# A change to a kernel

A Trainium2 kernel in raw Bass. Each change is traced through the code before it is run; then its result is given, and at the end why.

## The inputs

From the reference program:

~~~python
D_MODEL = 1024
BATCH = 1
SEQ = 1024
DEPTH = 1
N_Q_HEADS = 8
N_KV_HEADS = 2
HEAD_DIM = 64
Q_GROUP = N_Q_HEADS // N_KV_HEADS
ATTN_WIDTH = N_Q_HEADS * HEAD_DIM
KV_WIDTH = N_KV_HEADS * HEAD_DIM
WINDOW = 128
BLOCK = 128
N_BUCKETS = 32
MAX_DISTANCE = 128
NEG_INF = -1e30
SSM_WIDTH = D_MODEL // 2
SSM_GROUP = 16
SSM_GROUPS = SSM_WIDTH // SSM_GROUP
SSM_STATE = 64
DT_MIN = 1e-3
DT_MAX = 1e-1
N_BRANCHES = 2
D_FF = 4 * D_MODEL
IN_WIDTH = ATTN_WIDTH + 2 * KV_WIDTH + SSM_WIDTH + N_BRANCHES * D_MODEL
SPLITS = (ATTN_WIDTH, ATTN_WIDTH + KV_WIDTH, ATTN_WIDTH + 2 * KV_WIDTH,
          ATTN_WIDTH + 2 * KV_WIDTH + SSM_WIDTH, ATTN_WIDTH + 2 * KV_WIDTH + SSM_WIDTH + D_MODEL)
RMS_EPS = 1e-6
CHUNK = 128
A_GROUPS = 8
A_WIDTH = 512
A_HEAD = A_WIDTH // A_GROUPS
B_WIDTH = 512
CONV_WIDTH = 3
C_WIDTH = 512
POOL_WINDOWS = (2, 4, 8, 16)
C_GROUP = C_WIDTH // len(POOL_WINDOWS)
IN_TOTAL = 3 * A_WIDTH + 4 * B_WIDTH + 2 * C_WIDTH + 3 * D_MODEL
LN_EPS = 1e-5
def setup_inputs(seed=0):
    out = dict(first_inputs(seed))
    for name, value in second_inputs(seed + 1).items():
        if name != "x":
            out[name + "_2"] = value
    return out
def setup_inputs(seed=0):
    import zlib
    import numpy as np
    out = dict(_drawn_inputs(seed))
    spreads = {}
    factors = {'sinks': 6.553, 'lam_re': 8.0}
    for name, (base, spread) in spreads.items():
        noise = np.random.default_rng([zlib.crc32(name.encode()), seed]).standard_normal(out[name].shape)
        drawn = base * np.exp(spread * noise) if base else spread * noise
        out[name] = __import__('jax').numpy.asarray(drawn.astype(out[name].dtype))
    for name, factor in factors.items():
        out[name] = (out[name] * factor).astype(out[name].dtype)
    return out
~~~

## The kernel

This version passes the check below. Parts that the changes do not touch are left out, as marked.

~~~python
import concourse.bass as bass
from concourse import mybir
from contextlib import ExitStack
import numpy as np
P = 128
SEQ, D = 1024, 1024
KD = D // P
MT = SEQ // P
HALF = SEQ // 2
HEADS, KV, HD = 8, 2, 64
BUCKETS, WINDOW, MAXD = 32, 128, 128
G, C, NS = 32, 16, 64
TAU = 8
CH = SEQ // TAU
PAIRS = G // 2
W4 = 512
KW = W4 // P
FF = 4096
FCH = FF // W4
# ... lines 20 to 151 left out
_last, _turn, _ring = {}, [0, 0, 0, 0, 0, 0, 0, 0], 0
for _n, _load in enumerate(LOADS):
    if _n < 4:
        _slot, PLACE[_load] = _n, None
    elif _load[0] == 3 and _load[2] == (0, 0):
        PLACE[_load] = None
        continue
    else:
        if _load == (5, 0, "hidden"):
            _ring = 0
        _slot = _ring % (8 if _load[0] < 5 else 4)
        _ring += 1
        PLACE[_load] = _slot
    _turn[_slot] += 1
    LANDED_AT[_load] = (_slot, _turn[_slot])
    SLOT_PAST[_load] = _last.get(_slot)
    _last[_slot] = _load
def split_past(load):
    j, c, what = load
    s = STEP[j, c]
    if what == "hidden":
        return 2 * s + 1
    if (j, what) in ((0, (0, 0)), (2, (1, 1))):
        return 2 * s + 4
    return 2 * s + 2
for _fill in seven_fills(RUNS[1], (("X1a", "X1b", "A0a"), ("A1a", "A1b", "X0a"))):
    FILLS.append(_fill)
    _p, _j = _fill[0][1:]
    if _j == 3 and _p == SPACE_AT - 1:
        FILLS += [(("wr", 0), "A0b")]
    if _j in (3, 6) and 0 <= _p - SPACE_AT < 2:
        FILLS += [(("sg", 2 * (_p - SPACE_AT) + _j // 6, h), ("A0b", "X0b")[h]) for h in range(2)]
    if _j == 3 and 0 < _p - POOL_AT <= 4:
        FILLS += [(("pl", _p - POOL_AT - 1, 0), "A0b"), (("pl", _p - POOL_AT - 1, 1), "X0b")]
TAIL = [(n + "p", f) for n in MERGE_ORDER for f in range(8)]
FILLS += [(key, ("X1", "A0", "X0", "A1")[i % 4]) for i, key in enumerate(TAIL)]
LAST_ORDER = [(0, 0), (1, 0)] + [(p, j) for p in range(2) for j in range(1, 7)]
LAST_ORDER += [(p, j) for p in range(2, 4) for j in range(7)]
LAST_BANKS = (("X1a", "A0a", "X1b"), ("A0b", "X0a", "X0b"))
FILLS += [(("L", p, j), LAST_BANKS[p % 2]["abc".index("acabaca"[j])]) for p, j in LAST_ORDER]
LAST_SUMS = {3: (1, (0, 1)), 4: (1, (2, 3)), 9: (2, (0, 1)), 10: (2, (2, 3)), 16: (3, (0, 1)), 17: (3, (2, 3))}
LAST_SCALES = {7: 0, 9: 1, 13: 2, 15: 3, 20: 4, 22: 5, 27: 6}
LAST_QUARTER = {0: (0, 0), 1: (1, 1), 2: (0, 1), 3: (0, 0), 4: (1, 1), 5: (0, 1), 6: (1, 0)}
DONE = {key: n + 1 for n, (key, buf) in enumerate(FILLS)}
BUF = dict(FILLS)
TURN, COUNT = {}, {}
FIRST_HOME = {n: 2 * (RING[k[0]] % 2) for r, n, k in RUNS}
for _key, _buf in FILLS:
    TURN[_key] = COUNT.get(_buf, 0)
    COUNT[_buf] = TURN[_key] + 1
def turns_before(key, buf):
    return sum(1 for k, b in FILLS[:DONE[key] - 1] if b == buf)
RSTD_ORDER = [("x", m) for m in range(MT)] + [(n, m) for m in range(MT) for n in ("wo", "x1")]
for _m in range(MT):
    RSTD_ORDER += [("fo", _m)] + ([("x2", _m - 1)] if _m % 4 else []) + ([("x2", _m)] if _m % 4 == 3 else [])
RSTD_ORDER += [("v2", m) for m in range(MT)]
RSTD_ORDER += [("w3", m) for m in range(MT)]
RSTD = {key: n + 1 for n, key in enumerate(RSTD_ORDER)}
def bucket_rows():
    rows = np.zeros((BUCKETS + 1, ROWLEN), np.float32)
    half = BUCKETS // 2
    for m in range(ROWLEN):
        d = 2 * P - 1 - m
        if not 0 <= d < WINDOW:
            rows[BUCKETS, m] = 1.0
            continue
        b = d
        if d >= half:
            b = min(half + int(np.log(d / half) / np.log(MAXD / half) * (BUCKETS - half)), BUCKETS - 1)
        rows[b, m] = 1.0
    return rows
def hybrid_kernel(nc, io, out):
    f32, f32r = mybir.dt.float32, mybir.dt.float32r
    ALU, ACT, AX = mybir.AluOpType, mybir.ActivationFunctionType, mybir.AxisListType
    KB = 1024
    ctx = ExitStack()
    with ctx:
        arena = ctx.enter_context(nc.sbuf_tensor("arena", [P, 207 * 256], f32))
        ORIGIN = nc.sbuf_base - 207 * KB
        def at(name, shape, kib, dt=f32):
            return nc.alloc_sbuf_tensor_at(name, shape, dt, offset=ORIGIN + int(kib * KB))
        def sem(name):
            return ctx.enter_context(nc.semaphore(name))
        def dram(name, shape):
            return nc.dram_tensor(name, shape, f32, kind="Internal").ap()
        raw = at("raw", [P, 2, KD, 2 * P], 0)
        rawk = at("rawk", [P, 2, KW, W4], 0)
# ... lines 239 to 246 left out
        QC = [at("Q20", [P, 4, SEQ], 100.5, f32r), at("Q21", [P, 4, SEQ], 116.5, f32r)]
        KC = [at("K20", [P, SEQ], 132.5, f32r), at("K21", [P, SEQ], 136.5, f32r)]
        KL = at("KL", [P, SEQ], 202.5, f32r)
        VC = at("VC", [P, MT, KV, 2, HD], 140.5, f32r)
        vtmp = at("vtmp", [P, SEQ], 156.5)
        ust = [at("ust0", [P, SEQ], 168.5), at("ust1", [P, SEQ], 160.5)]
        bsel, rel = at("bsel", [BUCKETS + 1, ROWLEN], 160.5), at("rel", [BUCKETS + 1, HEADS], 162)
        brow = at("brow", [HEADS, ROWLEN], 162.5)
        AOH, AOL = at("AOH", [P, KW, SEQ], 100.5, f32r), at("AOL", [P, KW, SEQ], 116.5, f32r)
# ... lines 256 to 259 left out
        BB = at("BB", [P, 2, PAIRS, C], 34.5)
        Br, Bi = BB[:, 0], BB[:, 1]
        ct = at("ct", [P, 2, 256], 172.5)
        rt = at("rt", [P, 2, PAIRS * CH // 4], 174.5)
        BBr, BBi = at("BBr", [P, PAIRS, 2, C], 174.5), at("BBi", [P, PAIRS, 2, C], 176.5)
        RC, RS = at("RC", [P, PAIRS, CH], 178.5), at("RS", [P, PAIRS, CH], 186.5)
        Bbr, Bbi = at("Bbr", [P, PAIRS, C], 194.5), at("Bbi", [P, PAIRS, C], 195.5)
        CC = at("CC", [P, 2, PAIRS, C], 196.5)
        Cr, nCi = CC[:, 0], CC[:, 1]
        lam = at("lam", [P, 24, PAIRS], 198.5)
        Ar, Ai = at("Ar", [P, TAU + 1, PAIRS], 200), at("Ai", [P, TAU + 1, PAIRS], 200.5625)
        dsk, eye16 = at("dsk", [32, PAIRS], 201.125), at("eye16", [32, C], 201.1875)
        kd = at("kd", [32, PAIRS, C], 201.25)
        FXr, FXi = at("FXr", [P, PAIRS, TAU + 1, C], 34.5), at("FXi", [P, PAIRS, TAU + 1, C], 43.5)
        M1r, M1i = at("M1r", [P, PAIRS, TAU, C], 52.5), at("M1i", [P, PAIRS, TAU, C], 60.5)
        ETr, ETi = at("ETr", [P, PAIRS, P], 52.5), at("ETi", [P, PAIRS, P], 60.5)
        Hr, Hi = at("Hr", [P, PAIRS, CH], 52.5), at("Hi", [P, PAIRS, CH], 60.5)
        U, Lm = at("U", [P, G, CH], 68.5), at("Lm", [P, G, P], 84.5)
        Vr, Vi = at("Vr", [P, PAIRS // 2, CH], 132.5), at("Vi", [P, PAIRS // 2, CH], 136.5)
        Ysb = at("Ysb", [P, 2, 8, CH], 140.5)
        Dk = [at("Dk0", [P, PAIRS // 2, CH], 148.5), at("Dk1", [P, PAIRS // 2, CH], 194.5)]
        gin = [at("gin0", [P, SEQ], 152.5), at("gin1", [P, SEQ], 202.5)]
        Kt = at("Kt", [32, PAIRS, P], 156.5)
        T0, T1 = at("T0", [P, PAIRS // 2, CH], 164.5), at("T1", [P, PAIRS // 2, CH], 168.5)
        Z = at("Z", [P, KW, SEQ], 178.5)
        ZH, ZL = at("ZH", [P, KW, SEQ], 34.5, f32r), at("ZL", [P, KW, SEQ], 50.5, f32r)
        Z2H, Z2L = at("Z2H", [P, KW, SEQ], 66.5, f32r), at("Z2L", [P, KW, SEQ], 82.5, f32r)
        sg1 = at("sg1", [P, 2, SEQ], 186.5)
        Zn = [at("Zn%d" % i, [P, SEQ], o) for i, o in enumerate((156.5, 160.5, 132.5, 136.5))]
        gs = [at("gs%d" % i, [P, SEQ], o) for i, o in enumerate((164.5, 168.5, 194.5, 178.5, 186.5))]
        mi = [at("mi%d" % i, [P, SEQ], o) for i, o in enumerate((172.5, 202.5, 198.5, 182.5, 190.5))]
        XBH, XBL = at("XBH", [P, 2, KD, HALF], 100.5, f32r), at("XBL", [P, 2, KD, HALF], 132.5, f32r)
        WOH = [at("WOH0", [P, KD, W4], 34.5, f32r), at("WOH1", [P, KD, W4], 66.5, f32r)]
        WOL = [at("WOL0", [P, KD, W4], 50.5, f32r), at("WOL1", [P, KD, W4], 82.5, f32r)]
        WOR = at("WOR", [P, KD, W4], 50.5)
# ... lines 295 to 299 left out
        W2H, W2L = at("W2H", [P, 2, KW, W4], 66.5, f32r), at("W2L", [P, 2, KW, W4], 82.5, f32r)
        H2H, H2L = at("H2H", [P, 2, KW, HALF], 34.5, f32r), at("H2L", [P, 2, KW, HALF], 50.5, f32r)
        W2R, H2R = at("W2R", [P, 2, KW, W4], 82.5), at("H2R", [P, 2, KW, HALF], 50.5)
        ring = [at(f"ring{i}", [P, KW, HALF], o) for i, o in enumerate((148.5, 156.5, 116.5, 124.5, 132.5, 140.5, 100.5, 108.5))]
        kept = [at(f"kept{i}", [P, KW, W4], 8 * i) for i in range(CHUNKS)]
# ... lines 305 to 309 left out
        junk_c = at("junk_c", [P, W4], 98.5)
        V2WH = [at("V2WH0", [P, KW, W4], 16, f32r), at("V2WH1", [P, KW, W4], 58.5, f32r)]
        V2WL = [at("V2WL0", [P, KW, W4], 24, f32r), at("V2WL1", [P, KW, W4], 42.5, f32r)]
        V2WR = at("V2WR", [P, KW, W4], 42.5)
        V2, Y = at("V2", [P, MT, W4], 164.5), at("Y", [P, KW, SEQ], 180.5)
        wst = at("wst", [P, 8, P], 196.5)
        lnb = at("lnb", [P, W4], 118.5)
# ... lines 317 to 323 left out
        stage = [at(f"stage{i}", [P, SEQ], 164.5 + 4 * i) for i in range(3)]
        CG = [at(f"CG{h}", [P, SEQ], 116.5 + 4 * h) for h in range(2)]
        PH, YL = at("PH", [P, SEQ], 148.5, f32r), at("YL", [P, KW, SEQ], 180.5, f32r)
        PLH, PLL, PLR = (at(n, [P, KW, P], o, d) for n, o, d in (("PLH", 198.5, f32r), ("PLL", 152.5, f32r),
                                                                 ("PLR", 152.5, f32)))
        BVH = [at("BVH0", [P, 2, SEQ], 116.5, f32r), at("BVH1", [P, 2, SEQ], 148.5, f32r)]
        M = at("M", [P, KD, SEQ], 66.5)
        cvec, CVL, CVH = at("cvec", [P, KW, SEQ], 100.5), at("CVL", [P, KW, SEQ], 100.5, f32r), at("CVH", [P, KW, SEQ], 132.5, f32r)
        avec, AVL, AVH = at("avec", [P, KW, SEQ], 116.5), at("AVL", [P, KW, SEQ], 116.5, f32r), at("AVH", [P, KW, SEQ], 148.5, f32r)
        GC = [at(f"GC{f}", [P, SEQ], 164.5 + 4 * f) for f in range(KD)]
        GA = [at(f"GA{f}", [P, SEQ], (196.5 if f < 2 else 100.5 if f < 4 else 116.5) + 4 * f) for f in range(KD)]
        W3R, W3Q = at("W3R", [P, KD, D], 34.5), at("W3Q", [P, KD, D], 34.5, f32r)
        W3H = {(0, 0): at("W3H00", [P, KW, HALF], 164.5, f32r), (1, 0): at("W3H10", [P, KW, HALF], 188.5, f32r),
               (1, 1): at("W3H11", [P, KW, HALF], 140.5, f32r)}
        OT = [at("OT0", [P, KW, HALF], 172.5), at("OT1", [P, KW, HALF], 180.5), None, at("OT3", [P, KW, HALF], 100.5)]
        OTL = [at("OTL0", [P, KW, HALF], 172.5, f32r), at("OTL1", [P, KW, HALF], 180.5, f32r), None,
               at("OTL3", [P, KW, HALF], 100.5, f32r)]
        OTH = [at(f"OTH{n}", [P, KW, HALF], o, f32r) for n, o in enumerate((196.5, 132.5, 108.5, 116.5))]
        N1, N2, N3, N4 = (at(f"N{n + 1}", [P, KW, P], 156.5 + 2 * n) for n in range(4))
        ost = at("ost", [P, 4, D], 0)
        fgb, junk_d = at("fgb", [P, D], 148.5), at("junk_d", [P, D], 152.5)
        def column(n, at_=[0]):
            at_[0] += n
            return vec[:, at_[0] - n:at_[0]]
        cw, cb, psc, sink = column(CONV * KW), column(KW), column(KW), column(HEADS)
        mx, nm, den, es, rd = [column(8) for _ in range(5)]
        ss0, fr0, ssA, frA, ssB, frB, ssC0, ssC1, frC, ssD, frD, ssE, frE = [column(MT) for _ in range(13)]
        half_neg = column(1)
        group = column(KV)
        bn, ag, lnr = column(6 * MT), column(2 * MT), column(MT)
        lnm, lng = ss0, fr0[:, 0:KW]
        acc = {"A0": ctx.enter_context(nc.psum_tensor("A0", [P, 1024], f32)),
               "A1": ctx.enter_context(nc.psum_tensor("A1", [P, 1024], f32)),
               "X0": ctx.enter_context(nc.psum_tensor("X0", [P, 1024], f32)),
               "X1": ctx.enter_context(nc.psum_tensor("X1", [P, 1024], f32))}
        def psum(key):
            b = BUF[key]
            if len(b) == 2:
                return acc[b][:]
            h = "ab".index(b[2])
# ... lines 364 to 370 stand in the diff
        w_in_s = [sem("w_loaded0"), sem("w_loaded1")]
        w_hi, w_lo, tile_done = sem("w_hi"), sem("w_lo"), sem("tile_done")
        evicted = {b: sem("evicted_" + b) for b in COUNT}
        dchain, pchain, achain = sem("dve_chain"), sem("pool_chain"), sem("act_chain")
        x_in = [sem(f"x{m}_loaded") for m in range(MT)]
        id_in, pre1_in, bs_in, sink_in, vec_in = (sem("identity_loaded"), sem("pre1_loaded"), sem("bucket_rows_loaded"),
                                                  sem("sink_loaded"), sem("vectors_loaded"))
        rstd_made, ln_var = sem("rstd_made"), sem("ln_var")
        sq0, xn0 = sem("x_squared"), sem("x_normed")
        xt_hi, rel_set = sem("xt_hi"), sem("rel_set")
        q_hi, k_hi, v_hi, q_lo = sem("q_hi"), sem("k_hi"), sem("v_hi"), sem("q_lo")
        b_out, b_in = sem("b_stored"), sem("b_loaded")
        u_out, u_in = [sem("u_stored0"), sem("u_stored1")], [sem("u_loaded0"), sem("u_loaded1")]
        ssm_loaded = sem("ssm_loaded")
        dt_ready, angle_ready, trig_ready = sem("dt_ready"), sem("angle_ready"), sem("trig_ready")
        kz_ready, m1_ready = sem("group_k_low"), sem("m1_ready")
        g_out = [sem("gate_stored0"), sem("gate_stored1")]
        s_read, nm_ready, p_ready, pn_ready = sem("s_read"), sem("nm_ready"), sem("p_ready"), sem("p_normalised")
        pt_hi, ao_hi = sem("pt_hi"), sem("ao_hi")
        dk_ready, l_zero, k_copied, l_in = sem("dk_ready"), sem("l_zero"), sem("skip_added"), sem("l_filled")
        h_ready = sem("h_ready")
        gin_in, m_out = [sem("gin0_loaded"), sem("gin1_loaded")], [sem("attn_stored0"), sem("attn_stored1")]
        y_out, z_in = [sem("y_stored0"), sem("y_stored1")], [sem(f"z{b}_loaded") for b in range(KW)]
        z_act, zh_ready, zl_ready = sem("z_act"), sem("zh_ready"), sem("zl_ready")
        glu_mul, z2h, z2l = sem("glu_mul"), sem("z2_hi"), sem("z2_lo")
        merge_in, wo_in = [sem(f"merge{i}_loaded") for i in range(5)], sem("wo_loaded")
        pl_in = sem("pool_weights_loaded")
        m_sum, mh_ready, ml_ready = sem("m_sum"), sem("mh_ready"), sem("ml_ready")
        rows1_in, xr1_in = sem("rows1_loaded"), [sem(f"xr1_{i}_loaded") for i in range(3)]
        sqA, x1_made, x1_out = sem("o_squared"), sem("x1_made"), [sem(f"x1_stored{i}") for i in range(3)]
        sqB, xn1 = sem("x1_squared"), sem("x1_normed")
        hs_ready, out_hi, out_lo = sem("hidden_squared"), sem("out_split_hi"), sem("out_split_lo")
        a_sum, w_sum, step_done = sem("hidden_sum"), sem("out_weights_sum"), sem("out_step")
        rows2_in, sqC, x2_made = sem("rows2_loaded"), sem("f_squared"), sem("x2_made")
        x2_out = [sem(f"x2_{m}_stored") for m in range(MT)]
        sqD, xn2 = sem("x2_squared"), sem("x2_normed")
# ... lines 407 to 429 left out
        def perm(t):
            return t.rearrange("p (h t) -> p t h", t=TAU)
        def unperm(t):
            return t.rearrange("p (t h) -> p t h", t=TAU)
        def in_time(t):
            return t.rearrange("p (h t) -> p h t", t=TAU)
        def by_time(t):
            return t.rearrange("p (t h) -> p h t", t=TAU)
# ... lines 438 to 476 left out
        def pooled_past(p):
            return p - POOL_AT - 1 if 0 < p - POOL_AT <= 4 else None
        def split_at(p):
            return p - SPLIT_AT if p >= SPLIT_AT else None
        def summed_past(eng, t):
            u = t - 3
            if 0 <= u < 32:
                eng.wait_ge(a_sum, 4 * (u // 2) + (4 if u % 2 else 3))
        slot_in = [(merge_in[i], 64 if i < 3 else 32) for i in range(5)] + [(u_in[i], 16) for i in range(2)] + [(g_out[0], 256)]
        sums_out, kept_in = [(m_out[i], 64) for i in range(2)], y_out
        def landed(eng, load):
            if load[0] == 3 and load[2] == (0, 0):
                eng.wait_ge(kept_in[load[1] % 2], 16 * 2 * TAU + 16 * (load[1] // 2 + 1))
                return
            i, n = LANDED_AT[load]
            eng.wait_ge(slot_in[i][0], slot_in[i][1] + 16 * n)
        def sums_stored(eng, q):
            eng.wait_ge(sums_out[q % 2][0], sums_out[q % 2][1] + 16 * (q // 2 + 1))
        def load_home(load):
            j, c, what = load
            if PLACE[load] is not None:
                return ring[PLACE[load]][:]
            if j == 3:
                return kept[c][:]
            return (H2R if what == "hidden" else W2R)[:, j]
        def out_weights(s):
            j, c = STEPS[s]
            return load_home((j, c, WEIGHT_OF[j]))
        def out_hidden(s):
            return load_home(STEPS[s] + ("hidden",))
        def out_homes(s):
            if s == len(STEPS) - 1:
                return ringr[0][:], ringr[2][:], ringr[1][:], ringr[3][:]
            return H2H[:, s % 2], H2L[:, s % 2], W2H[:, s % 2], W2L[:, s % 2]
        def step_past(eng, s):
            j, c = STEPS[s]
            if c == CHUNKS - 1:
# ... lines 514 to 519 stand in the diff
            return slice(P * (m % 4), P * (m % 4 + 1))
        @block.sync
        def _(sp):
            state = [0]
            def panel_free(key):
                p = PANEL_AT[key]
                assert p == state[0]
                state[0] += 1
                if p in PANEL_PAST:
                    sp.wait_ge(w_lo, LAST_OF[PANEL_PAST[p]])
                return SLOT[p]
            def panel(key, src):
                s = panel_free(key)
                dst = raw[:, s, 0:DEPTH_K.get(key[0], KD), :]
                sp.dma_start(dst, src).then_inc(w_in_s[s], 16)
            w1 = io["w_in"].rearrange("o (k p) n -> p (o k) n", p=P)
            w2 = io["w_in_2"].rearrange("o (k p) n -> p (o k) n", p=P)
            xv = io["x"].rearrange("b (m p) d -> p (b m) d", p=P)
            qw = io["w_in"][:, :, 0:512].rearrange("o (k p) (a n) -> a p (o k) n", p=P, a=2)
            for i in range(2):
                for m in range(4 * i, 4 * i + 4):
                    sp.dma_start(xtok[:, m, :], xv[:, m, :]).then_inc(x_in[m], 16)
                    if m == 0:
                        sp.dma_start(pre1[:], bass.AP(io["norm_mix_pre"].tensor, 0, [[0, P], [1, D]])).then_inc(pre1_in, 16)
                s = panel_free(("q", 2 * i))
                for a in range(2):
                    sp.dma_start(raw[:, s, :, a * P:(a + 1) * P], qw[a][:, :, P * i:P * (i + 1)]).then_inc(w_in_s[s], 16)
            with nc.allow_non_contiguous_dma("small parameters"):
                sp.dma_start(lam[:, 0:3, :], io["ssm_rates"]).then_inc(ssm_loaded, 16)
                sp.dma_start(CC[:], io["ssm_c"]).then_inc(ssm_loaded, 16)
                sp.dma_start(BB[:], io["ssm_b"]).then_inc(ssm_loaded, 16)
                sp.dma_start(dsk[:], io["ssm_skip"]).then_inc(ssm_loaded, 16)
                sp.dma_start(eye16[:], io["eye16"]).then_inc(ssm_loaded, 16)
                panel(("kv", 0), w1[:, :, 512:768])
                sp.dma_start(cw.rearrange("p (j t) -> p j t", j=CONV),
                             io["conv_w_2"].rearrange("o j (t p) -> p (o j) t", p=P)).then_inc(vec_in, 16)
                sp.dma_start(cb, io["conv_b_2"].rearrange("o (t p) -> p (o t)", p=P)).then_inc(vec_in, 16)
# ... lines 557 to 562 left out
            G0 = 512 + 2 * P + W4
            ud = u_scr.rearrange("(t c) (g h) -> g c t h", c=C, g=G)
            def u_store(t):
                freed(sp, ("u", t))
                for g in range(8):
                    sp.dma_start(ud[8 * t + g], ust[t % 2][g * C:(g + 1) * C, :].rearrange("c (t h) -> c t h", t=TAU)
# ... lines 569 to 573 left out
                    u_store(1)
                    u_store(2)
                    u_store(3)
                panel(("g", 2 * i), w1[:, :, G0 + 256 * (i % 8):G0 + 256 * (i % 8 + 1)])
            wa = io["w_attn_branch"].rearrange("o (g j d) n -> g d (o j) n", g=KV, d=HD)
            def attn_panel(i):
                s = panel_free(("at", 2 * i))
                for g in range(KV):
                    sp.dma_start(raw[g * HD:(g + 1) * HD, s, 0:4, :], wa[g][:, :, 256 * i:256 * (i + 1)]
                                 ).then_inc(w_in_s[s], 16)
            def gate_in(f):
                if f >= 2:
                    sp.wait_ge(m_out[f % 2], 16 * (f // 2))
                sp.dma_start(gin[f % 2][:], g_scr[f * P:(f + 1) * P, :]).then_inc(gin_in[f % 2], 16)
            attn_panel(0)
            attn_panel(1)
            filled(sp, ("g", 31))
            for n in range(2):
                sp.wait_ge(u_out[n], 16 * 16)
            for h in range(2):
                sp.dma_start(U[:, 16 * h:16 * h + 16, :], u_scr[:, 16 * CH * h:16 * CH * (h + 1)].rearrange(
                    "p (g h) -> p g h", g=16)).then_inc(u_in[h], 16)
            for n in range(2):
                sp.wait_ge(g_out[n], 16 * 16)
            sp.wait_ge(s_read, 16)
            gate_in(0)
            gate_in(1)
            attn_panel(2)
            sp.wait_ge(l_zero, 1)
            sp.wait_ge(k_copied, 1)
            Lv = Lm[:].rearrange("p (a b) m -> p a b m", b=2)
            for t in range(TAU):
                for g2 in range(2):
                    sp.dma_start(Lv[t * C:(t + 1) * C, :, g2, t * C:P], Kt[g2 * C:(g2 + 1) * C, :, 0:P - t * C]
                                 ).then_inc(l_in, 16)
            for f in (2, 3):
                gate_in(f)
# ... lines 611 to 634 stand in the diff
                if f >= 5:
                    sp.wait_ge(ml_ready, f - 4)
                sp.dma_start(gs[f % 5][:], g_scr[(8 + f) * P:(9 + f) * P, :]).then_inc(merge_in[f % 5], 16)
                sp.dma_start(mi[f % 5][:], m_scr[f * P:(f + 1) * P, :]).then_inc(merge_in[f % 5], 16)
            sp.wait_ge(h_ready, 2)
            filled(sp, ("k", 1))
            sp.wait_ge(m_out[0], 64)
            sp.wait_ge(m_out[1], 64)
            wsb = io["w_ssm_branch"].rearrange("o (k p) n -> p (o k) n", p=P)
            wo1 = io["w_out"].rearrange("o (k p) n -> p (o k) n", p=P)
            panel(("sb", 0), wsb[:, :, 0:256])
            merge_load(0)
            merge_load(1)
            panel(("sb", 2), wsb[:, :, 256:512])
            merge_load(2)
            panel(("sb", 4), wsb[:, :, 512:768])
            sp.wait_ge(glu_mul, 4)
            merge_load(3)
            sp.wait_ge(z2l, 4)
            merge_load(4)
            filled(sp, ("gl", 3))
            assert state[0] == PANEL_AT["wo", 0]
            state[0] += 1
            for i in range(2):
                sp.dma_start(WOR[:, :, 256 * i:256 * (i + 1)], wo1[:, :, 256 * i:256 * (i + 1)]).then_inc((wo_in, sink_in)[i], 16)
            panel(("sb", 6), wsb[:, :, 768:1024])
            for f in range(5, 8):
                merge_load(f)
            for i in range(2, 4):
                panel(("wo", i), wo1[:, :, 256 * i:256 * (i + 1)])
            sp.wait_ge(ml_ready, 5)
            sp.dma_start(post1[:], bass.AP(io["norm_mix_post"].tensor, 0, [[0, P], [1, D]])).then_inc(rows1_in, 16)
            sp.dma_start(pre2[:], bass.AP(io["norm_mlp_pre"].tensor, 0, [[0, P], [1, D]])).then_inc(rows1_in, 16)
            for m in range(2):
                sp.dma_start(xr1[m][:], xv[:, m, :]).then_inc(xr1_in[m], 16)
            wf1 = io["w_ff_in"].rearrange("o (k p) n -> p (o k) n", p=P)
            wf2 = io["w_ff_out"].rearrange("o (q t p) n -> t p (o q) n", t=2, p=P)
# ... lines 672 to 685 left out
            def h_store(T):
# ... lines 687 to 691 left out
                else:
                    sp.dma_start(a_scr[0, i], S[:, HALF:SEQ]).then_inc(x1_out[T % 3], 16)
# ... lines 694 to 696 left out
            def out_load(load):
# ... lines 698 to 710 left out
                else:
                    src = wf2[what[0]][:, 4 * c:4 * c + 4, W4 * what[1]:W4 * (what[1] + 1)]
# ... lines 713 to 717 left out
            def kept_load(c):
                if c >= 2:
                    sp.wait_ge(kept_in[c % 2], 16 * 2 * TAU + 16 * (c // 2))
                sp.dma_start(kept[c][:], wf2[0][:, 4 * c:4 * c + 4, 0:W4]).then_inc(kept_in[c % 2], 16)
# ... lines 722 to 767 left out
            sp.dma_start(rawk[:, slot], w2[:, 0:KW, A_V:A_V + W4]).then_inc(w_in_s[slot], 16)
# ... lines 769 to 777 left out
            sp.dma_start(V2WR[:], w2[:, KW:KD, A_V:A_V + W4]).then_inc(v2w_in, 16)
# ... lines 779 to 812 left out
            sp.dma_start(lnb[:], bass.AP(io["ln_b_2"].tensor, 0, [[0, P], [1, W4]])).then_inc(block2_in, 16)
# ... lines 814 to 855 left out
            for f in range(2):
                gate_load("a", f, GA[f][:], z_in[0])
# ... lines 858 to 879 left out
            for i in range(1, 4):
                for f in (2 * i, 2 * i + 1):
                    gate_load("a", f, GA[f][:], z_in[i])
# ... lines 883 to 907 left out
        def _(act):
# ... lines 909 to 1071 left out
            u_copy(3)
            for u, (n, g) in enumerate(UNITS16):
                if u + 1 < 16:
                    group_low(u + 1)
                gate(2 * u)
                filled(act, ("pt", u))
                if u == 0:
                    act.wait_ge(u_out[1], 16 * 16)
                else:
                    filled(act, ("o", u - 1))
                half = slice(1, 2) if n == 0 else slice(0, 2)
                A(PTH[:, half], psum(("pt", u)).rearrange("p (h j t) -> p h j t", h=2, j=4)[:, half], ACT.Copy
                  ).then_inc(pt_hi, 1)
                hi(RING_KEYS[RING["g", 2 * u] + 2])
                if u + 1 < 16:
                    exps(u + 1)
                hi(RING_KEYS[RING["g", 2 * u] + 3])
                gate(2 * u + 1)
                filled(act, ("o", u))
                hp = slice(g * HD, (g + 1) * HD)
                A(AOH[hp, :, n * P:(n + 1) * P], psum(("o", u))[0:HD].rearrange("p (j t) -> p j t", j=4), ACT.Copy
                  ).then_inc(ao_hi, 1)
            for b in range(4):
                filled(act, ("et", b))
                A((ETr, ETi)[b // 2][:, (b % 2) * 8:(b % 2) * 8 + 8, :],
                  psum(("et", b)).rearrange("p (a t) -> p a t", a=8), ACT.Copy).then_inc(evicted[BUF["et", b]], 1)
            def attn_store(f):
                freed(act, ("at", f))
                act.dma_start(m_scr[f * P:(f + 1) * P, :], gin[f % 2][:]).then_inc(m_out[f % 2], 16)
            def kernel_copy(h):
                filled(act, ("k", h))
                A(Kt[:, 8 * h:8 * h + 8, :], psum(("k", h))[0:32, :].rearrange("p (a m) -> p a m", a=8), ACT.Copy
                  ).then_inc(evicted[BUF["k", h]], 1)
            def y_copy(b):
                filled(act, ("y", b))
                if b >= 2:
                    act.wait_ge(y_out[b % 2], 16 * TAU)
# ... lines 1109 to 1121 stand in the diff
                act.wait_ge(z_act, t + 1)
                A(ZH[:, t, :], Zn[t][:], ACT.Copy).then_inc(zh_ready, 1)
            act.wait_ge(s_read, 16)
            kernel_copy(0)
            kernel_copy(1)
            hi(("at", 2))
            attn_store(0)
            hi(("at", 3))
            attn_store(1)
            hi(("at", 4))
            hi(("at", 5))
            attn_store(2)
            y_copy(0)
            y_copy(1)
            y_store(1)
            hi(("at", 6))
            attn_store(3)
            attn_store(4)
            y_copy(2)
            y_copy(3)
            y_store(3)
            hi(("at", 7))
            gelu(0)
            attn_store(5)
            gelu(1)
            hi(("gl", 0))
            hi(("gl", 1))
            gelu(2)
            gelu(3)
            attn_store(6)
            attn_store(7)
            for t in range(KW):
                hi((("gl", t + 2) if t < 2 else ("sb", t - 2)))
                filled(act, ("gl", t))
                if t >= 2:
                    act.wait_ge(z2l, t - 1)
                A(sg1[:, t % 2, :], psum(("gl", t)), ACT.Sigmoid).then_inc(evicted[BUF["gl", t]], 1)
# ... lines 1159 to 1228 left out
            def seven_func(p, j):
# ... lines 1230 to 1234 left out
                dst = dst[:, 0:HALF] if j == 3 else dst[:, HALF:SEQ]
# ... lines 1236 to 1325 left out
            def product_copies(j, row, n):
                for m in range(4):
# ... lines 1328 to 1333 left out
                    A(F[:, row + m, W4 * n:W4 * (n + 1)], psum(("S", j, m)), ACT.Copy).then_inc(evicted[BUF["S", j, m]], 1)
            def f_square(m):
                for n in range(2):
# ... lines 1337 to 1339 left out
                    mean_square(2 * m + n, F[:, m, W4 * n:W4 * (n + 1)], junk_c[:], (ssC0, ssC1)[n][:, m:m + 1], sqC)
# ... lines 1341 to 1474 left out
        def _(dve):
# ... lines 1476 to 1641 left out
            for h in range(2):
                n = mark(nc.vector.tensor_copy(Dk[h][:], lam[:, 19, 8 * h:8 * h + 8].rearrange("p (a o) -> p a o", o=1)
                                               .to_broadcast([P, PAIRS // 2, CH])))
# ... lines 1645 to 1655 left out
            for h in range(2):
# ... lines 1657 to 1660 left out
                if h:
                    dve.wait_ge(h_ready, 1)
# ... lines 1663 to 1677 left out
                a, b = slice(1, CH), slice(0, CH - 1)
# ... lines 1679 to 1687 left out
                TT(Hi[:, pr, a], Hi[:, pr, a], T1[:, :, b], ALU.add).then_inc(h_ready, 1)
# ... lines 1689 to 1753 left out
            def convolve(j, tap):
                i, h = j // 2, j % 2
                G, out = CG[h][:], Y[:, 2 * i + h, :]
                if tap == 2:
                    return mark(TS(out, G, cw[:, 2 * KW + j:2 * KW + j + 1], cb[:, j:j + 1], ALU.mult, ALU.add))
                s = 2 - tap
                ins = STT(out[:, s:], G[:, :SEQ - s], cw[:, tap * KW + j:tap * KW + j + 1], out[:, s:], ALU.mult, ALU.add)
# ... lines 1761 to 1763 left out
            def seven_dve(p, j):
# ... lines 1765 to 1767 left out
                cols = slice(0, HALF) if j in (3, 6) else slice(HALF, SEQ)
                filled(dve, key)
                if j == 6:
                    X = Y[:, 2 * i + 1, cols]
# ... lines 1772 to 1804 left out
                if kind == "b" and n in (1, 2):
                    freed(dve, key)
                    X, G = Y[:, 2 * i + h, cols], CG[h][:, cols]
                    mixed[0] = mark(TT(G if n == 1 else X, G, X, ALU.mult))
# ... lines 1809 to 1811 left out
            def b_gate(p, h):
# ... lines 1813 to 1818 left out
                X = Y[:, 2 * i + h, :]
                TT(X, X, CG[h][:], ALU.mult).then_inc(b_product, 1)
            def c_gate(p, h):
# ... lines 1822 to 1827 left out
                X = Y[:, 2 * i + h, :]
                TT(X, X, CG[h][:], ALU.mult).then_inc(c_product, 1)
            def pool_shift(t, n):
# ... lines 1831 to 1838 left out
                mark(TT(dst[:, shift:], src[:, shift:], src[:, :SEQ - shift], ALU.add))
# ... lines 1840 to 1861 left out
            def hidden_sum(q, n):
                E, O, S = stage[2 * q % 3], stage[(2 * q + 1) % 3], SB[q % 2]
                first, second = slice(0, HALF), slice(HALF, SEQ)
# ... lines 1865 to 2003 left out
            def part(row, n):
                return F[:, row, W4 * n:W4 * (n + 1)]
# ... lines 2006 to 2134 left out
            def a_space(t):
# ... lines 2136 to 2141 left out
                for h in range(2):
# ... lines 2143 to 2145 left out
                    X = Y[:, t, HALF * h:HALF * (h + 1)]
# ... lines 2147 to 2157 left out
                dst, left, right = ((OT[0][:], q[0][1], q[0][0]), (OT[1][:], q[1][1], OT[0][:]),
                                    (q[0][1], q[1][1], q[0][1]), (OT[3][:], q[1][0], OT[1][:]))[n]
                TT(dst, left, right, ALU.subtract).then_inc(t_raw, 1)
            W3_SUMS = (("c", 4), ("c", 5), ("c", 6), ("a", 0))
            W3_LOWS = (("c", 7), ("a", 1), ("a", 3), ("a", 5), ("a", 6))
            def w3_low(n):
                src, low, high = W3_SPLIT[n]
                dve.wait_ge(t_high, 8 + n + 1)
                TT(low, src, high[:].bitcast(f32), ALU.subtract).then_inc(t_low, 1)
            def last_low(q):
                dve.wait_ge(n_hi, q + 1)
                TT(last_home(WL, q), last_weights(*LAST_ORDER[q]), last_home(WH, q).bitcast(f32), ALU.subtract
                   ).then_inc(n_lo, 1)
            def last_sums(p, ns):
                first, second = M[:, :, 2 * P * p:2 * P * p + P], M[:, :, 2 * P * p + P:2 * P * (p + 1)]
                w11, w12, w21, w22 = first[:, 0:KW], first[:, KW:KD], second[:, 0:KW], second[:, KW:KD]
                if p == 0 and ns[0] == 0:
                    dve.wait_ge(m_added_d, 16)
                for n in ns:
                    if n == 1 or n == 3:
                        dve.wait_ge(s_made, 4 * len(SEVEN) + 4 * p + (1 if n == 1 else 3))
                    dst, left, right, op = ((N1, w21, w22, ALU.add), (N2, N1[:], w11, ALU.subtract), (N3, w11, w21, ALU.subtract),
                                            (N4, w12, N2[:], ALU.subtract))[n]
                    TT(dst[:], left, right, op).then_inc(s_made, 1)
            def last_add(q):
                p, j = LAST_ORDER[q]
                key, rows = ("L", p, j), last_rows(p, j)
                filled(dve, key)
                if j == 0:
                    for t in (2 * p, 2 * p + 1):
                        dve.wait_ge(xr3_in[t % 4], 32 + 16 * (t // 4 + 1))
                if 3 <= j < 6:
                    freed(dve, ("L", p, j - 3))
                TT(rows, rows, psum(key), ALU.add).then_inc(evicted[BUF[key]], 1)
            def merge(s, f):
                key = (s + "p", f)
                filled(dve, key)
# ... lines 2195 to 2201 stand in the diff
                    dve.wait_ge(branch_hi, (8 if s == "b" else 12) + f + 1)
                    low, source, high = (CVL, cvec, CVH) if s == "b" else (AVL, avec, AVH)
                    TT(low[:, f, :], source[:, f, :], high[:, f, :].bitcast(f32), ALU.subtract).then_inc(branch_lo, 1)
                if s != "b":
                    freed(dve, key)
                    if s == "c":
                        freed(dve, ("bp", f))
                    else:
                        dve.wait_ge(m_added_d, f + 1)
                    TT(M[:, f, :], M[:, f, :], G, ALU.add).then_inc(m_added_d, 1)
            for s in MERGE_ORDER:
                for f in range(8):
                    r = RING[s + "p", f] + 2
                    if r < len(RING_KEYS):
                        lo(RING_KEYS[r])
                    if s == "a" and f == 7:
                        last_low(0)
                        last_low(1)
                    merge(s, f)
                    if (s, f) in W3_SUMS:
                        w3_sum(W3_SUMS.index((s, f)))
                    if (s, f) in W3_LOWS:
                        w3_low(W3_LOWS.index((s, f)))
            last_sums(0, (0, 1))
            last_low(2)
            last_low(3)
            last_sums(0, (2, 3))
            for q in range(len(LAST_ORDER)):
                if q != 3:
                    last_add(q)
                if q == 2:
                    w3_low(5)
                    last_add(3)
                if q + 4 < len(LAST_ORDER):
                    last_low(q + 4)
                if q == 2:
                    w3_low(6)
                if q in LAST_SUMS:
                    last_sums(*LAST_SUMS[q])
# ... lines 2241 to 2253 left out
        def _(pe):
# ... lines 2255 to 2454 left out
            def skip_kernels(h):
                begin(("k", h))
                for a in range(8):
                    dst = psum(("k", h))[0:32, a * P:(a + 1) * P]
                    for n, (bb, fx) in enumerate(((BBr, FXr), (BBi, FXi))):
                        last = mm(dst, bb[:, 8 * h + a].rearrange("p b c -> p (b c)"),
                                  fx[:, 8 * h + a, 0:TAU].rearrange("p t c -> p (t c)"), start=(n == 0), stop=(n == 1))
# ... lines 2462 to 2469 left out
            def carried(b):
                pe.wait_ge(h_ready, b // 2 + 1)
# ... lines 2472 to 2523 left out
            def wo_half(m, n, ks=range(KD)):
# ... lines 2525 to 2528 left out
                return token_tile(psum(("wo", m))[:, W4 * n:W4 * (n + 1)], xb_tokens, lambda k: WOH[n][:, k, :],
# ... lines 2530 to 2728 left out
        def _(pool):
# ... lines 2730 to 2811 left out
            def over_c(a):
                return a.rearrange("p (a o) -> p a o", o=1).to_broadcast([P, PAIRS, C])
            c1_, c2_ = (ct[:, n, :].rearrange("p (a c) -> p a c", c=C) for n in (0, 1))
# ... lines 2815 to 2819 left out
            for n in range(2, TAU + 1):
# ... lines 2821 to 2831 left out
            while m < CH:
# ... lines 2833 to 2840 left out
                if m < CH:
# ... lines 2842 to 2845 left out
            for n in range(TAU + 1):
# ... lines 2847 to 2858 left out
            for t in range(TAU):
                n = TAU - 1 - t
# ... lines 2861 to 2867 left out
            link(TT(kd[:], dsk[:].rearrange("p (a o) -> p a o", o=1).to_broadcast([32, PAIRS, C]),
                    eye16[:].rearrange("p (o c) -> p o c", o=1).to_broadcast([32, PAIRS, C]), ALU.mult))
# ... lines 2870 to 2874 left out
            TT(Kt[:, :, 0:C], Kt[:, :, 0:C], kd[:], ALU.add).then_inc(k_copied, 1)
# ... lines 2876 to 2909 left out
def shape_constants():
    window = np.array([[w / min(t + 1, w) for t in range(16)] for w in POOLS], np.float32)
    return {"eye": np.eye(P, dtype=np.float32), "eye16": np.tile(np.eye(C, dtype=np.float32), (2, 1)),
            "bucket_rows": bucket_rows(), "window_scale": window}
def laid_out(inputs):
# ... lines 2915 to 2921 left out
    more["ssm_b"] = np.stack([states(n).transpose(1, 2, 0, 3).reshape(P, PAIRS, C) for n in ("b_re", "b_im")], axis=1)
    more["ssm_c"] = np.stack([states(n).transpose(1, 3, 0, 2).reshape(P, PAIRS, C) for n in ("c_re", "c_im")], axis=1)
    more["ssm_skip"] = np.asarray(inputs["d_skip"])[0].reshape(PAIRS, 2 * C).T
    more["w_s_t"] = np.asarray(inputs["w_s_2"])[0].transpose(2, 0, 1)
    return {name: np.ascontiguousarray(a) for name, a in more.items()}
def kernel(**inputs):
# ... lines 2928 to 2935 left out
    out = nc.dram_tensor("out", (1, SEQ, D), mybir.dt.float32, kind="ExternalOutput").ap()
# ... lines 2937 to 2939 left out
~~~

## The check

Each version is built for the chip and then run in the instruction-level simulator with its race detector on. The run must end, and the outputs must be finite and agree with the reference within bounds. A version can fail by a data race, a semaphore race, a deadlock, NaN or inf, wrong values, a read of memory that it has not written, or a refusal by the build. The simulator fills memory that was never written with NaN and refuses most reads of bytes that still belong to an earlier tile. The race detector takes semaphore waits and drains, with what follows from them, as order. Queue order serves between TensorE's matmuls and transposes, except in the row-tile case below; on another engine it does not order a compute instruction's write after an earlier compute instruction's read, whatever the distance. It also counts as data races, when nothing orders them, two engines on one PSUM bank and 32-partition quadrant, reads included; two matmuls from different row tiles of one tiling mode into one bank and quadrant; and two Pool instructions in which different Q7 cores both read or both write the same 16 partitions, the cores being counted from each operand's start partition. A wait on an engine's compute instruction covers its earlier compute instructions. Most reads of SBUF or PSUM bytes last written under another tensor's name are refused, padding included.

## Change 1, to the kernel above

~~~diff
--- before.py
+++ after.py
@@ -364,7 +364,7 @@
             return acc[b[:2]][:, HALF * h:HALF * (h + 1)]
         g_scr, m_scr = dram("g_scr", [16 * P, SEQ]), dram("m_scr", [KD * P, SEQ])
         x1_scr, x2_scr = dram("x1_scr", [SEQ, D]), dram("x2_scr", [SEQ, D])
-        u_scr, y_scr = dram("u_scr", [P, G * CH]), dram("y_scr", [W4, SEQ])
+        u_scr = dram("u_scr", [P, G * CH])
         g2_scr, av_scr, cv_scr = dram("g2_scr", [3 * D, SEQ]), dram("av_scr", [W4, SEQ]), dram("cv_scr", [W4, SEQ])
         a_scr = dram("a_scr", [7, 16, P, HALF])
         b_scr = dram("b_scr", [HEADS, P, ROWLEN])
@@ -514,6 +514,8 @@
                 filled(eng, ("S", j, 3))
             else:
                 eng.wait_ge(step_done, s + 1 - sum(1 for i in range(s) if STEPS[i][1] == CHUNKS - 1))
+        def z_rows(t, b):
+            return Z[:, b, t * CH:(t + 1) * CH].rearrange("(g c) h -> c g h", c=C)
         def wide(t):
             return t.rearrange("p (h t) -> p h t", h=2)
         def tok(m):
@@ -611,24 +613,17 @@
             attn_panel(3)
             gate_in(4)
             wg = io["w_glu"].rearrange("o (k p) n -> p (o k) n", p=P)
-            yv = y_scr.rearrange("(g c) (t h) -> t c g h", c=C, t=TAU)
             def y_store(b):
                 freed(sp, ("y", b))
+                if b == 0:
+                    sp.wait_ge(h_ready, 2)
                 for t in range(TAU):
-                    sp.dma_start(yv[t][:, 8 * b:8 * b + 8], Ysb[t * C:(t + 1) * C, b % 2]).then_inc(y_out[b % 2], 16)
-            def z_load(b):
-                sp.wait_ge(y_out[b % 2], 16 * TAU * (b // 2 + 1))
-                sp.dma_start(Z[:, b, :], y_scr[b * P:(b + 1) * P, :]).then_inc(z_in[b], 16)
+                    sp.dma_start(z_rows(t, b), Ysb[t * C:(t + 1) * C, b % 2]).then_inc(y_out[b % 2], 16)
             y_store(0)
-            sp.wait_ge(h_ready, 2)
-            z_load(0)
-            z_load(1)
             gate_in(5)
             panel(("gl", 0), wg[:, :, 0:256])
             gate_in(6)
             y_store(2)
-            z_load(2)
-            z_load(3)
             panel(("gl", 2), wg[:, :, 256:512])
             gate_in(7)
             def merge_load(f):
@@ -1109,13 +1104,14 @@
                 A(Ysb[:, b % 2].rearrange("p (a b) t -> p b a t", b=2),
                   psum(("y", b)).rearrange("p (b a t) -> p b a t", b=2, a=4), ACT.Copy
                   ).then_inc(evicted[BUF["y", b]], 1)
-            yv = y_scr.rearrange("(g c) (t h) -> t c g h", c=C, t=TAU)
             def y_store(b):
                 freed(act, ("y", b))
+                if b == 1:
+                    act.wait_ge(h_ready, 2)
                 for t in range(TAU):
-                    act.dma_start(yv[t][:, 8 * b:8 * b + 8], Ysb[t * C:(t + 1) * C, b % 2]).then_inc(y_out[b % 2], 16)
+                    act.dma_start(z_rows(t, b), Ysb[t * C:(t + 1) * C, b % 2]).then_inc(y_out[b % 2], 16)
             def gelu(t):
-                act.wait_ge(z_in[t], 16)
+                act.wait_ge(y_out[t % 2], 16 * TAU * (t // 2 + 1))
                 A(in_time(Zn[t][:]), by_time(Z[:, t, :]), ACT.Gelu_apprx_tanh).then_inc(z_act, 1)
                 if t == 0:
                     filled(act, ("y", 3))
@@ -2195,7 +2191,7 @@
                 if s != "a" and f % 4 == 0:
                     dve.wait_ge((gate_b_in if s == "b" else gate_c_in)[f // 4], 32 + 64)
                 if s == "a" and f % 2 == 0:
-                    dve.wait_ge(z_in[f // 2], 16 + 32)
+                    dve.wait_ge(z_in[f // 2], 32)
                 G = M[:, f, :] if s == "b" else (GC if s == "c" else GA)[f][:]
                 TT(G, psum(key), G, ALU.mult).then_inc(evicted[BUF[key]], 1)
                 if s != "a" and f < 4:
~~~

### Trace

**Step 1. The hunks, in order.**
- `y_scr` disappears. It was the DRAM scratch `[W4, SEQ]`.
- `z_rows(t, b)` is new: `Z[:, b, t * CH:(t + 1) * CH].rearrange("(g c) h -> c g h", c=C)`, a view of the SBUF tensor `Z`.
- SP: `y_store(0)` and `y_store(2)` write `z_rows` instead of DRAM, on `y_out[0]`. `z_load` and its waits on `y_out` go. The `h_ready` wait moves into `y_store(0)`.
- ACT: `y_store(1)` and `y_store(3)` write `z_rows`, on `y_out[1]`. The first gains `h_ready >= 2`.
- ACT: `gelu(t)` waits on `y_out[t % 2]` instead of `z_in[t]`.
- DVE: `merge` waits `z_in[f // 2] >= 32` instead of 48.

**Step 2. Is anything left that names `y_scr`?** Both printed `yv` lines and `z_load` are removed. The printed lines hold no other use of it.

**Step 3. Shapes of the new transfer.** `C = 16`, `TAU = 8`, `CH = 128`. For t = 0, b = 0 the source is `Ysb[0:16, 0]`, shape [16, 8, 128]. The destination has c = 16, g = 8, h = 128. For t = 3, b = 1 the source is `Ysb[48:64, 1]` and the destination columns are 384:512 of block 1. For t = 7, b = 3 they are `Ysb[112:128, 1]` and columns 896:1024 of block 3. Element counts match at 16384 each, and both are fp32, so no cast is asked of these SP and ACT queues.

**Step 4. Semaphore values on `y_out`.** Each store is 8 DMAs of 16, hence 128. `y_out[0]` carries b = 0 and b = 2. Can increments from store 2 meet the `gelu(0)` wait for 128 early? Store 2 needs `freed(sp, ("y", 2))`, and `y_copy(2)` first waits for `y_out[0] >= 16 * TAU` = 128, so store 0 has landed in full. `y_out[1]` works the same way with b = 1 and 3. `gelu(2)` and `gelu(3)` wait for 256, the total. `kept_in = y_out` starts from `16 * 2 * TAU` = 256, which is unchanged.

**Step 5. Semaphore values on `z_in`.** The 16 from `z_load` is gone. The later `gate_load("a", f, GA[f][:], z_in[i])` calls are two per i. The old threshold 16 + 32 allowed 32 for those two; the new one is 32. The counts agree. The body of `gate_load` is left out.

**Step 6. Overwriting the old contents of `Z`.** `Z` takes 178.5 to 194.5 KiB, where `RC` (178.5) and `RS` (186.5) stand. Formerly SP waited for `h_ready >= 2` before `z_load(0)`. Now SP waits before store 0 and ACT before store 1. Store 2 follows store 0 on SP and store 3 follows store 1 on ACT, so each queue carries the wait ahead of its writes.

**Step 7. Can the new ACT wait close a cycle?** ACT now stops after `y_copy(1)` and before `hi(("at", 6))`. SP already held `gate_in(5)` behind `h_ready >= 2`, so the second scan did not depend on the gate of column 5. `gate_in(4)` needs `attn_store(2)`, which ACT issues earlier. Much of the PE order and DVE scan is left out, so the absence of a cycle cannot be fully proved; no printed line makes the scan need `("at", 6)`.

**Step 8. Are the new destinations legal and do they reach the intended bytes?** `Z` is `at("Z", [P, KW, SEQ], 178.5)`, one row per partition of 4 * 1024 = 4096 fp32, or 16 KiB. Splitting its 128 partitions as `(g c)` and ordering them c, g, h gives:
- dim 0: step one row, count 16;
- dim 1: step 16 rows, count 8;
- dim 2: step 1, count 128.

The second dimension is a partition move of 16. The DMA page of the Trainium skill says that an SBUF-side pattern whose non-leading dimension steps whole partitions is built and runs but mis-addresses, because descriptor generation takes the partition from dim 0 only and applies later steps inside that partition's row. Its exemption is a destination walked through a shape register, and none is used here: the slices are Python constants.

The old code did this blocking on the DRAM side. `yv[t][:, 8 * b:8 * b + 8]` had the g step in HBM, and `Z[:, b, :]` was then loaded with plain partitions.

**Step 9. Where do the bytes go?** Dim 0 names partitions 0 to 15 only. The g step is 16 * 4096 = 65536 elements = 262144 bytes, while a partition has 224 KiB active and `Z` a row of 16 KiB. For g = 0, partitions 0 to 15 receive correct rows. For g = 1, c = 0, the intended place is partition 16, but the step runs 256 KiB past the start in partition 0. That is outside the tensor and past the active bytes. Even taken as a raw address with a 256 KiB stride per partition, it reaches partition c + g, at most 22, never 16g + c for the whole range. Trips t = 3 and t = 7 only change the column offset. All 32 DMAs have this form.

**Step 10. Who reads those bytes?** `gelu(0)` reads `by_time(Z[:, t, :])` over all 128 partitions. Under the dim-0 rule, partitions 23 to 127 of `Z` have no writer, since the removed `z_load` was the only printed plain one. They still hold `RC` and `RS` bytes, written under other names, and a read of those is refused. So the failure is either an out-of-bounds DMA at `y_store(0)` or a refused read at `gelu(0)`.

**Step 11. Could the build catch it first?** Dim 0 steps exactly one row, which is the partition form a check usually asks for, and the skill describes this class as building. A refusal remains possible, as does a simulator that follows the flat indexing; in the latter case steps 3 to 6 would hold and it would pass.

**Step 12. Weighing.** Counts, shapes and reuse of `RC`/`RS` close. The partition step in `z_rows` occurs on every schedule and precedes any effect on values. The forecast is an access outside the tensor or a read of `Z` bytes that nobody wrote under that name, with a build refusal as the nearest alternative.

Verdict before the run: it reads memory that it has not written, or goes out of bounds (chance of passing: 20 in 100).

### Result

The version was refused by the build.

~~~text
AssertionError: Cannot rearrange SBTensorHandle or PSumTensorHandle across different partitions
  line 523, in hybrid_kernel: @block.sync
  line 622, in _: y_store(0)
  line 621, in y_store: sp.dma_start(z_rows(t, b), Ysb[t * C:(t + 1) * C, b % 2]).then_inc(y_out[b % 2], 16)
  line 518, in z_rows: return Z[:, b, t * CH:(t + 1) * CH].rearrange("(g c) h -> c g h", c=C)
~~~

## Trying a fix

Step 8 found the fault. `z_rows` at line 518 splits the 128 partitions of `Z` as `(g c)`; the message refuses a rearrange across different partitions, reached from `y_store(0)`. A repair must name 16 adjacent partitions per DMA. ACT's stores share `z_rows`, so both queues need it.

~~~diff
--- before.py
+++ after.py
@@ -515,6 +515,12 @@
             else:
                 eng.wait_ge(step_done, s + 1 - sum(1 for i in range(s) if STEPS[i][1] == CHUNKS - 1))
-        def z_rows(t, b):
-            return Z[:, b, t * CH:(t + 1) * CH].rearrange("(g c) h -> c g h", c=C)
+        def z_store(eng, b):
+            for t in range(TAU):
+                for g in range(8):
+                    eng.dma_start(Z[g * C:(g + 1) * C, b, t * CH:(t + 1) * CH], Ysb[t * C:(t + 1) * C, b % 2, g]
+                                  ).then_inc(z_in[b] if g else y_out[b % 2], 16)
+        def z_stored(eng, b):
+            eng.wait_ge(y_out[b % 2], 16 * TAU * (b // 2 + 1))
+            eng.wait_ge(z_in[b], 16 * 7 * TAU)
         def wide(t):
             return t.rearrange("p (h t) -> p h t", h=2)
@@ -618,6 +624,5 @@
                 if b == 0:
                     sp.wait_ge(h_ready, 2)
-                for t in range(TAU):
-                    sp.dma_start(z_rows(t, b), Ysb[t * C:(t + 1) * C, b % 2]).then_inc(y_out[b % 2], 16)
+                z_store(sp, b)
             y_store(0)
             gate_in(5)
@@ -1101,5 +1106,5 @@
                 filled(act, ("y", b))
                 if b >= 2:
-                    act.wait_ge(y_out[b % 2], 16 * TAU)
+                    z_stored(act, b - 2)
                 A(Ysb[:, b % 2].rearrange("p (a b) t -> p b a t", b=2),
                   psum(("y", b)).rearrange("p (b a t) -> p b a t", b=2, a=4), ACT.Copy
@@ -1109,8 +1114,7 @@
                 if b == 1:
                     act.wait_ge(h_ready, 2)
-                for t in range(TAU):
-                    act.dma_start(z_rows(t, b), Ysb[t * C:(t + 1) * C, b % 2]).then_inc(y_out[b % 2], 16)
+                z_store(act, b)
             def gelu(t):
-                act.wait_ge(y_out[t % 2], 16 * TAU * (t // 2 + 1))
+                z_stored(act, t)
                 A(in_time(Zn[t][:]), by_time(Z[:, t, :]), ACT.Gelu_apprx_tanh).then_inc(z_act, 1)
                 if t == 0:
@@ -2192,5 +2196,5 @@
                     dve.wait_ge((gate_b_in if s == "b" else gate_c_in)[f // 4], 32 + 64)
                 if s == "a" and f % 2 == 0:
-                    dve.wait_ge(z_in[f // 2], 32)
+                    dve.wait_ge(z_in[f // 2], 16 * 7 * TAU + 32)
                 G = M[:, f, :] if s == "b" else (GC if s == "c" else GA)[f][:]
                 TT(G, psum(key), G, ALU.mult).then_inc(evicted[BUF[key]], 1)
~~~

Each DMA now names 16 adjacent partitions on both sides, 128 fp32 long, so no partition split remains. A block takes 64 DMAs: 8 keep `y_out` at 128 per store, and 56 bring `z_in[b]` to 896, which `y_copy`, `gelu` and `merge` count. The base of `kept_in` stays 256. New risks are a left-out wait on `z_in` and the cycle through ACT's `h_ready` wait that step 7 left open; both look less likely than a pass. Chance of passing: 77 in 100.

The patched version passed the check.

The pass confirms that 16-partition slices build and that 128 on `y_out` and 896 on `z_in[b]` close; the patched version was not run on a chip. It cures the fault and keeps the direct stores into `Z`, but gives up one DMA per `t`: a block takes 64 instead of 8. The run met no cycle through ACT's `h_ready` wait and no conflict with a left-out wait on `z_in`; the other hunks of change 1 ran only together with this patch. The try's "must name 16 adjacent partitions per DMA" is too strong: the blocking can also stay on a DRAM tensor, as in the code before the change, though that takes the change back.

## Why change 1 failed

The deciding rule is the builder's, and it comes from the message: a view of an `SBTensorHandle` or `PSumTensorHandle` may not be rearranged across different partitions. It applies when the view is made, before `dma_start` has its arguments, so where the bytes would land was never tested. Before the change the `(g c)` split was made on the DRAM tensor `y_scr`, and `z_load` wrote `Z[:, b, :]` with its partitions plain.

On a chip. The build refuses this version, so no program exists and nothing reaches a chip.

The trace in hindsight. Steps 8 and 11 went wrong in part. Step 8 found the right expression and the partition step of 16, but took "is built and runs" as settled for this builder. Step 11 then argued that "Dim 0 steps exactly one row, which is the partition form a check usually asks for". That looks at the finished access pattern, while the refusal comes earlier, at the `rearrange` call.

In the kernel before the change, the printed `rearrange` calls on SBUF and PSUM views keep the leading partition axis whole and first; the `(g c)` and `(k p)` splits of a row axis stand on DRAM tensors. That contrast was a reason for step 12 to give a build refusal more weight; it put the out-of-bounds access and the refused read first, and neither was the result.

Step 10 also mixes two readings: under the dim-0 rule only partitions 0 to 15 are named, while "23 to 127" belongs to the raw-address reading of step 9. Its out-of-bounds DMA and refused read were never put to the test.

The counts in steps 4 and 5 hold on recount for the version as changed, with the 16 per `gate_load` inferred from the old threshold because its body is left out. Step 7 left open whether ACT's `h_ready` wait closes a cycle; the patched version keeps that wait before `y_store(1)` and ran to its end.

To carry over. When a change drops a DRAM bounce and moves its blocking onto an SBUF tensor, check whether any `rearrange` splits or reorders the partition axis. This builder refuses a view of an `SBTensorHandle` or `PSumTensorHandle` rearranged across partitions at the call, before any DMA rule is consulted; the view in this run both split and reordered them.
